# A change to a kernel

A Trainium2 kernel in raw Bass. Each change is traced through the code before it is run; then its result is given, and at the end why.

## The inputs

From the reference program:

~~~python
D_MODEL = 1024
BATCH = 1
SEQ = 256
DEPTH = 1
GRID_W = 64
ATTN_HEADS = 8
HEAD_DIM = 64
ATTN_WIDTH = ATTN_HEADS * HEAD_DIM
WIN_ROWS = 8
WIN_COLS = 16
Q_COLS = 16
BAND_COLS = 2 * WIN_COLS
CONV_WIDTH = D_MODEL - ATTN_WIDTH
CONV_K = 31
IN_WIDTH = 3 * ATTN_WIDTH + 2 * CONV_WIDTH
N_EXPERTS = 16
EC_CAPACITY_FACTOR = 2
EXPERT_FF = 2048
NORM_EPS = 1e-6
CTX_LEN = 256
N_ADA = 6
DIFF_HEADS = 8
DIFF_DH = 64
Q_W = 2 * DIFF_HEADS * DIFF_DH
K_W = 2 * DIFF_HEADS * DIFF_DH
V_W = DIFF_HEADS * 2 * DIFF_DH
ATTN_OUT = V_W
Q_BLK = 128
ROPE_BASE = 10000.0
SGU_CHUNK = 128
SGU_GROUPS = 8
SGU_W = 1024
SGU_GROUP_W = SGU_W // SGU_GROUPS
Z_W = 2 * SGU_W
GATE_W = 2 * D_MODEL
IN_W = Q_W + K_W + V_W + Z_W + GATE_W
PEER_HEADS = 8
PEER_N_KEYS = 128
PEER_N_EXPERTS = PEER_N_KEYS * PEER_N_KEYS
PEER_TOPK = 16
PEER_PK_DIM = 128
PEER_Q_DIM = 2 * PEER_PK_DIM
PEER_BLK = 128
RMS_EPS = 1e-6
_drawn_inputs = setup_inputs
def setup_inputs(seed=0):
    out = dict(first_inputs(seed))
    for name, value in second_inputs(seed + 1).items():
        if name != "x":
            out[name + "_2"] = value
    return out
def setup_inputs(seed=0):
    import zlib
    import numpy as np
    out = dict(_drawn_inputs(seed))
    spreads = {}
    factors = {'rpb': 3.313,
     'conv_ln_g': 3.01,
     'conv_ln_b': 3.164,
     'attn_out_g': 3.298,
     'conv_out_g': 3.202,
     'norm2_g': 4.326,
     'g_pre_mix_2': 6.353,
     'g_post_mix_2': 7.188,
     'g_pre_ffn_2': 2.728,
     'g_post_ffn_2': 8.0,
     'b_gate_2': 8.0,
     'lambda_q1_2': 4.053,
     'lambda_k1_2': 2.784,
     'lambda_q2_2': 8.0,
     'lambda_k2_2': 8.0,
     'subln_g_2': 8.0,
     'sgu_ln_g_2': 8.0,
     'sgu_ln_b_2': 8.0,
     'sgu_b_2': 8.0}
    for name, (base, spread) in spreads.items():
        noise = np.random.default_rng([zlib.crc32(name.encode()), seed]).standard_normal(out[name].shape)
        drawn = base * np.exp(spread * noise) if base else spread * noise
        out[name] = __import__('jax').numpy.asarray(drawn.astype(out[name].dtype))
    for name, factor in factors.items():
        out[name] = (out[name] * factor).astype(out[name].dtype)
    return out
~~~

## The kernel

This version passes the check below. Parts that the changes do not touch are left out, as marked.

~~~python
import concourse.bass as bass
import concourse.mybir as mybir
import numpy as np
F32 = mybir.dt.float32
U32 = mybir.dt.uint32
ALU = mybir.AluOpType
ACT = mybir.ActivationFunctionType
AX = mybir.AxisListType.X
MULT, ADD, SUB, MAX, EQ = ALU.mult, ALU.add, ALU.subtract, ALU.max, ALU.is_equal
STOP = 0
NS = 6
SLOT = 4096
NARENA = 25960
PACK = [
    ("ident", 128), ("g1", 8), ("cw", 124), ("cb", 4), ("c", 8), ("cctx", 8),
    ("ones", 128), ("iota_t", 256), ("iota_p", 2), ("cos", 128), ("sin", 64), ("sel2", 2), ("iota16", 16),
    ("agc", 4), ("cog", 4), ("g2", 8), ("lng", 4), ("lnb", 4),
    ("gpre", 8), ("gpost", 8), ("gpf", 8), ("gpostf", 8), ("bada", 48), ("subln", 1), ("sgub", 8),
    ("wr", 128), ("lam", 256), ("swT", 1024), ("skT", 256),
]
OFF = {}
_o = 0
# ... lines 23 to 25 left out
NPACK = _o
NPACKA = OFF["ones"][0]
class Tok:
    def __init__(self, eng, at):
        self.eng, self.at = eng, at
class Eng:
    def __init__(self, sem):
        self.sem, self.items, self.marked = sem, [], set()
    def __call__(self, f, *a, after=(), **kw):
        self.items.append((flat(after), f, a, kw, None))
        return Tok(self, len(self.items) - 1)
    def dma(self, f, *a, after=(), sem=None, **kw):
        self.items.append((flat(after), f, a, kw, sem))
    def wait(self, *after):
        self.items.append((flat(after), None, (), {}, None))
    def last(self):
        n = len(self.items) - 1
        while n >= 0 and (self.items[n][1] is None or self.items[n][4] is not None):
            n -= 1
        return Tok(self, n) if n >= 0 else None
def flat(x):
    if x is None:
        return []
    if isinstance(x, (list, tuple)):
        if len(x) == 2 and isinstance(x[1], int):
            return [x]
        return [z for y in x for z in flat(y)]
    return [x]
def emit(engines):
# ... lines 55 to 60 left out
    for e, _ in engines:
        n = 0
        for i in range(len(e.items)):
            if i in e.marked:
                n += 1
                value[(id(e), i)] = n
    def run(e, eng):
        seen = {}
        for i, (waits, f, a, kw, sem) in enumerate(e.items):
            need = {}
            for t in waits:
                s, v = (t.eng.sem, value[(id(t.eng), t.at)]) if isinstance(t, Tok) else t
                if v > seen.get(id(s), 0) and v > need.get(id(s), (s, 0))[1]:
                    need[id(s)] = (s, v)
# ... lines 75 to 77 left out
            if f is not None:
                ins = f(*a, **kw)
                if sem is not None:
                    ins.then_inc(sem, 16)
                elif i in e.marked:
                    ins.then_inc(e.sem, 1)
    return run
def build(nc, D, out):
    from contextlib import ExitStack
    ctx = ExitStack()
    with ctx:
        def sem(name):
            return ctx.enter_context(nc.semaphore(name))
        PK = ctx.enter_context(nc.sbuf_tensor("PK", [128, NPACK], F32))
        AR = ctx.enter_context(nc.sbuf_tensor("AR", [128, NARENA + NS * SLOT], F32))
        PS = ctx.enter_context(nc.psum_tensor("PS", [128, 8, 512], F32))
        pe, v, act, pool = nc.tensor, nc.vector, nc.scalar, nc.gpsimd
        T, V, A, G, SP = (Eng(sem(n)) for n in ("s_pe", "s_dve", "s_act", "s_pool", "s_sp"))
        s_pk, s_pkb, s_x, s_bias, s_out = sem("s_pk"), sem("s_pkb"), sem("s_x"), sem("s_bias"), sem("s_out")
        s_slot = [sem(f"s_slot{i}") for i in range(NS)]
        def pk(name):
            o, w = OFF[name]
            return PK[:, o:o + w]
        ident = pk("ident")
        ones = pk("ones")
        lim = [NARENA]
        def ar(off, *shape):
            n = 1
            for s in shape:
                n *= s
            assert off + n <= lim[0], (off, shape)
            t = AR[:, off:off + n]
            if len(shape) == 2:
                return t.rearrange("p (a b) -> p a b", a=shape[0])
            if len(shape) == 3:
                return t.rearrange("p (a b c) -> p a b c", a=shape[0], b=shape[1])
            return t
        ST = {"n": 0, "ids": list(range(NS)), "free": [None] * NS, "filled": [0] * NS}
        def load(src, *shape):
            i = ST["ids"][ST["n"] % len(ST["ids"])]
            ST["n"] += 1
            assert ST["free"][i] != "held"
            n = 1
            for s in shape:
                n *= s
            dst = AR[:, NARENA + i * SLOT:NARENA + i * SLOT + n]
            if len(shape) == 2:
                dst = dst.rearrange("p (a b) -> p a b", a=shape[0])
            if len(shape) == 3:
                dst = dst.rearrange("p (a b c) -> p a b c", a=shape[0], b=shape[1])
            SP.dma(nc.sync.dma_start, dst, src, after=[ST["free"][i]], sem=s_slot[i])
            ST["free"][i] = "held"
            ST["filled"][i] += 16
            return i, dst, (s_slot[i], ST["filled"][i])
        def freed(i, *toks):
            ST["free"][i] = list(toks)
        bank_free = [None] * 8
        turn = {"n": 0, "ids": list(range(8))}
        def bank():
            for _ in turn["ids"]:
                b = turn["ids"][turn["n"] % len(turn["ids"])]
                turn["n"] += 1
                fr = bank_free[b]
                if fr != "held":
                    break
            assert fr != "held"
            bank_free[b] = "held"
            return b, fr
        def fence():
            t = [e.last() for e in (T, V, A, G)]
            for e in (V, A, G):
                e.wait(*t)
        X = ar(0, 2, 1024)
        XN = ar(2048, 2, 1024)
        HT = ar(4096, 8, 256)
        MOD = ar(6144, 48, 2)
        SM = ar(6240, 336)
        smn = {"n": 0}
        W0 = 6576
        def small(n):
            o = smn["n"]
            smn["n"] += n
            assert smn["n"] <= 336
            return SM[:, o:o + n]
        SP.dma(nc.sync.dma_start, X, D["x"].rearrange("(a p) d -> p a d", p=128), sem=s_x)
        SP.dma(nc.sync.dma_start, PK[:, 0:NPACKA], D["pk"][:, 0:NPACKA], sem=s_pk)
        tpk, tpkb, tx = (s_pk, 16), (s_pkb, 16), (s_x, 16)
        def rstd(dst, src, n, eps, after):
            t = V(v.tensor_scalar, dst, src, 1.0 / n, eps, MULT, ADD, after=after)
            t = A(act.activation, dst, dst, ACT.Sqrt, after=[t])
            return V(v.reciprocal, dst, dst, after=[t])
        def row_scale(dst, after, n=1024, eps=1e-6):
            ss = dst
            t = [A(act.activation, XN[:, a, :], X[:, a, :], ACT.Square, accum_out=ss[:, a:a + 1], after=after) for a in range(2)]
            t = rstd(ss, ss, n, eps, t)
            return [V(v.tensor_scalar, XN[:, a, :], X[:, a, :], ss[:, a:a + 1], None, MULT, after=[t]) for a in range(2)]
        def turned1(src, strided, d, scale, bias, after):
            ts = []
            for q in range(2):
                b, fr = bank()
                for jj in range(4):
                    j = 4 * q + jj
                    s = src[:, j::8] if strided else src[:, j * 128:(j + 1) * 128]
                    t = T(pe.transpose, PS[:, b, jj * 128:(jj + 1) * 128], s, ident, after=[after, fr, tpk])
                dq = d[:, 4 * q:4 * q + 4, :]
                p = PS[:, b, :].rearrange("p (j t) -> p j t", j=4)
                if scale is None:
                    t = A(act.copy, dq, p, after=[t])
                else:
                    t = V(v.tensor_tensor, dq, p, scale[:, 4 * q:4 * q + 4].unsqueeze(2).broadcast_to([128, 4, 128]), MULT, after=[t])
                bank_free[b] = t
                if bias is not None:
                    t = V(v.tensor_tensor, dq, dq, bias[:, 4 * q:4 * q + 4].unsqueeze(2).broadcast_to([128, 4, 128]), ADD, after=[t])
                ts.append(t)
            return ts
        def turned(src, strided, dst, scale, bias, after):
            return [turned1(src[:, a, :], strided, dst[:, :, a * 128:(a + 1) * 128], scale, bias, after[a]) for a in range(2)]
        def proj_tok(w, wt, src, a, after):
            b, fr = bank()
            for j in range(8):
                t = T(pe.matmul, PS[:, b, :], src[:, j, a * 128:(a + 1) * 128], w[:, j, :], start=(j == 0), stop=(j == 7),
                      after=[wt, fr, after])
            return b, t
        def proj_feat(w, wt, src, e, after):
            b, fr = bank()
            for q in range(2):
                for j in range(8):
                    t = T(pe.matmul, PS[:, b, q * 256:(q + 1) * 256], w[:, j, (e + q) * 128:(e + q + 1) * 128], src[:, j, :],
                          start=(j == 0), stop=(j == 7), after=[wt, fr, after])
            return b, t
        def finish(src, after):
            SP.dma(nc.sync.dma_start, out.rearrange("(a p) d -> p a d", p=128), src, after=after, sem=s_out)
            SP.wait((s_out, 16))
        o = W0
        QT = ar(o, 4, 256)
        KT = ar(o + 1024, 4, 256)
        VT = ar(o + 2048, 2, 512)
        UP = ar(o + 3072, 4, 286)
        o += 3072 + 1144
        DW = ar(o, 4, 256)
        SQ = ar(o + 1024, 4, 256)
        S1 = ar(o + 2048, 4, 2, 256)
        PT = ar(o + 4096, 2, 2, 256)
        AT = ar(o + 5120, 2, 512)
        MT = ar(o + 6144, 8, 256)
        MR = ar(NARENA - 1280, 1024)
        SCP = ar(NARENA - 256, 8, 32)
        TMPR = ar(o + 9472, 256)
        MX = ar(o + 9728, 32)
        LS = ar(o + 9760, 16)
        BIAS = ar(o + 9776, 8, 512)
        t0 = G(pool.memset, UP, 0.0)
        t1 = G(pool.memset, SCP, 0.0)
        ss1 = small(2)
        tn = row_scale(ss1, [tx])
        th = turned(XN, True, HT, pk("g1"), None, tn)
        def wchunk(name, n, pj):
            w = D[name]
            w = w.rearrange("(p j) n -> p j n", j=8) if pj else w.rearrange("(j p) n -> p j n", p=128)
            return load(w[:, :, n * 512:(n + 1) * 512], 8, 512)
        ia, wa, wta = wchunk("w_in", 3, True)
# ... lines 239 to 261 left out
        for n, dst in ((0, QT), (1, KT)):
# ... lines 263 to 286 left out
        def ada(p):
            ev = []
            for half in range(2):
                n = 2 * p + half
                i, w, wt = wchunk("w_ada_2", n, True)
                b, fr = bank()
                for j in range(8):
                    g = j % 4
                    t = T(pe.matmul, PS[32 * g:32 * g + 32, b, :], SCP[:, j, :], w[:, j, :], start=(j < 4), stop=(j >= 4),
                          after=[wt, fr, tsc], skip_group_check=True)
                freed(i, t)
                te = A(act.copy, MR[:, half * 512:(half + 1) * 512], PS[:, b, :], after=[t, mr_free[0]])
                bank_free[b] = te
                ev.append(te)
            def turn_columns():
                for j in range(8):
                    c = (p * 8 + j) * 2
                    t = T(pe.matmul, PS[:, bM, c:c + 2], MR[:, j::8], pk("sel2"), start=True, stop=True, after=[ev, bank_free[bM], tpkb])
                mr_free[0] = t
                te = V(v.tensor_tensor, MOD[:, p * 8:(p + 1) * 8, :], PS[:, bM, p * 16:(p + 1) * 16].rearrange("p (j i) -> p j i", i=2),
                       pk("bada")[:, p * 8:(p + 1) * 8].unsqueeze(2).broadcast_to([128, 8, 2]), ADD, after=[t])
                tmod.append(te)
                bank_free[bM] = te
            return turn_columns
        cv = {}
        def conv_mean():
            b, fr = bank()
            for j in range(4):
                t = T(pe.matmul, PS[:, b, 0:256], ones, DW[:, j, :], start=(j == 0), stop=(j == 3), after=[tc, fr, tpkb])
            t = V(v.scalar_tensor_tensor, DW, PS[:, b, 0:256].unsqueeze(1).broadcast_to([128, 4, 256]), -1.0 / 512, DW, MULT, ADD, after=[t])
            bank_free[b] = t
            cv["sq"] = A(act.activation, SQ, DW, ACT.Square, after=[t])
# ... lines 319 to 332 left out
        def conv_stat():
            b, fr = bank()
            for a in range(2):
                for j in range(4):
                    t = T(pe.matmul, PS[:, b, a:a + 1], SQ[:, j, a * 128:(a + 1) * 128], ones[:, 0:1], start=(j == 0), stop=(j == 3),
                          after=[cv["sq"], fr])
            t = V(v.tensor_copy, ssc, PS[:, b, 0:2], after=[t])
            bank_free[b] = t
            cv["rstd"] = rstd(ssc, ssc, 512, 1e-6, [t])
# ... lines 342 to 381 left out
        def turn_p(i):
            for h in (2 * i, 2 * i + 1):
                r, rr = h % 4, h % 2
                b, fr = bank()
                for kb in range(2):
                    for a in range(2):
                        t = T(pe.transpose, PS[:, b, kb * 256 + a * 128:kb * 256 + (a + 1) * 128], S1[:, r, a, kb * 128:(kb + 1) * 128],
                              ident, after=[soft[h], fr])
                sfree[r] = t
                t = A(act.copy, PT[:, rr, :, :].rearrange("p a k -> p (a k)"), PS[:, b, :], after=[t, ptfree[rr]])
                bank_free[b] = t
                turnd[h] = t
# ... lines 394 to 426 left out
        cols2()
        out_half(1, ssc, cv["rstd"], cv["mt"])
        turn_p(3)
        values(3)
        ssa = small(2)
        JQ = S1[:, :, :, :].rearrange("p r a k -> p r (a k)")
        tsa = [A(act.activation, JQ[:, a, :], AT[:, a, :], ACT.Square, accum_out=ssa[:, a:a + 1], after=[tat, sfree]) for a in range(2)]
        tma = []
        for a in range(2):
# ... lines 436 to 438 left out
            t = V(v.tensor_tensor, MT[:, 0:4, a * 128:(a + 1) * 128], PS[:, b, :].rearrange("p (j t) -> p j t", j=4),
                  pk("agc").unsqueeze(2).broadcast_to([128, 4, 128]), MULT, after=[t])
            bank_free[b] = t
            tma.append(t)
        tsa = rstd(ssa, ssa, 512, 1e-6, tsa)
        out_half(0, ssa, tsa, tma)
        tX = [tXc[0][0], tXc[0][1], tXc[1][0], tXc[1][1]]
        if STOP == 1:
            finish(X, tX)
        fence()
        KCT = ar(W0, 8, 256)
        VC = ar(W0 + 2048, 2, 1024)
        o = W0 + 4096
        XS = ar(o, 8, 512)
        OH = ar(o + 4096, 2, 512)
        GE = ar(o + 5120, 2, 2, 256)
        SG = ar(o + 6144, 512)
        HID = ar(o + 6656, 512)
        HDT = ar(o + 7168, 4, 128)
        EO = ar(o + 7680, 2, 512)
        o += 8704
        LG = ar(o, 2, 16)
        AFT = ar(o + 32, 2, 256)
        TV = ar(o + 544, 32)
        TI = ar(o + 576, 32).bitcast(U32)
        TF = ar(o + 608, 32)
        BD = ar(o + 640, 16, 32)
        REP = ar(o + 1152, 2, 4, 32)
        IG = ar(o + 1408, 4, 16)
        msk = ar(o + 1472, 2)
        HCT = ar(o + 1536, 8, 256)
        CX = ar(o + 3584, 2, 1024)
        if STOP != 1:
            cols3 = ada(3)
            ss2 = small(2)
            tn = row_scale(ss2, tX)
            th = turned(XN, True, HT, pk("g2"), None, tn)
            wr = pk("wr").rearrange("p (j e) -> p j e", j=8)
            b, fr = bank()
            for a in range(2):
                for j in range(8):
                    t = T(pe.matmul, PS[:, b, a * 16:(a + 1) * 16], HT[:, j, a * 128:(a + 1) * 128], wr[:, j, :], start=(j == 0), stop=(j == 7),
                          after=[th, fr])
            cols3()
            cols4 = ada(4)
            lm = small(4)
            t2 = V(v.tensor_reduce, lm[:, 0:2], PS[:, b, 0:32].rearrange("p (a e) -> p a e", a=2), AX, MAX, after=[t])
            t2 = V(v.tensor_scalar, lm[:, 2:4], lm[:, 0:2], -1.0, None, MULT, after=[t2])
            t3 = [A(act.activation, LG[:, a, :], PS[:, b, a * 16:(a + 1) * 16], ACT.Exp, bias=lm[:, 2 + a:3 + a], accum_out=lm[:, a:a + 1],
                    after=[t2]) for a in range(2)]
            bank_free[b] = t3
# ... lines 490 to 498 left out
            for r in range(4):
                src, dst = AFT[0:16, r % 2, :], AFT[0:16, (r + 1) % 2, :]
                t = V(v.max, TV[0:16, r * 8:r * 8 + 8], src, after=[t])
                ti = V(v.max_index, TI[0:16, r * 8:r * 8 + 8], TV[0:16, r * 8:r * 8 + 8], src, after=[t])
                if r < 3:
                    t = V(v.match_replace, dst, TV[0:16, r * 8:r * 8 + 8], src, -1.0, after=[ti])
            tf = V(v.tensor_copy, TF[0:16, :], TI[0:16, :], after=[ti])
            tb = V(v.tensor_tensor, BD[0:16, :, :], TF[0:16, :].unsqueeze(1).broadcast_to([16, 16, 32]),
                   ident[0:16, 0:16].unsqueeze(2).broadcast_to([16, 16, 32]), MULT, after=[tf])
            tr = [V(v.tensor_copy, REP[0:16, 0, :, :], TF[0:16, :].unsqueeze(1).broadcast_to([16, 4, 32]), after=[tf]),
                  V(v.tensor_copy, REP[0:16, 1, :, :], TV[0:16, :].unsqueeze(1).broadcast_to([16, 4, 32]), after=[tf])]
            b, fr = bank()
            t = T(pe.matmul, PS[:, b, :], ones[0:16, :], BD[0:16, :, :].rearrange("p a b -> p (a b)"), start=True, stop=True, after=[tb, fr])
# ... lines 512 to 524 left out
            for j in range(8):
                b, fr = bank()
                for a in range(2):
                    t = T(pe.matmul, PS[:, b, :], XN[:, a, j::8], OH[:, a, :], start=(a == 0), stop=(a == 1), after=[tn, toh, fr])
                if j % 2:
                    t = A(act.activation, XS[:, j, :], PS[:, b, :], ACT.Copy, scale=pk("g2")[:, j:j + 1], after=[t])
                else:
                    t = V(v.tensor_scalar, XS[:, j, :], PS[:, b, :], pk("g2")[:, j:j + 1], None, MULT, after=[t])
                bank_free[b] = t
                txs.append(t)
            COL = small(64).rearrange("p (q j) -> p q j", q=8)
            lam = small(4)
            lamj = small(128)
            early = {}
            def columns():
# ... lines 540 to 554 left out
            def context():
                ic, CIN, tcin = load(D["ctx"].rearrange("(a p) d -> p a d", p=128), 2, 1024)
                ssx = small(2)
                t = [A(act.activation, CX[:, a, :], CIN[:, a, :], ACT.Square, accum_out=ssx[:, a:a + 1], after=[tcin, tmod]) for a in range(2)]
                t = rstd(ssx, ssx, 1024, 1e-6, t)
                early["cx"] = [V(v.tensor_scalar, CX[:, a, :], CIN[:, a, :], ssx[:, a:a + 1], None, MULT, after=[t]) for a in range(2)]
                freed(ic, early["cx"])
            def context_turned():
                early["hc"] = turned(CX, True, HCT, COL[:, 1, :], COL[:, 6, :], [[x, early["col"]] for x in early["cx"]])
                early["kc"], early["vc"] = [], []
            def context_keys(n):
                i, w, wt = wchunk("w_in_2", 2 + n, True)
                for e in (0, 2):
                    b, t = proj_feat(w, wt, HCT, e, early["hc"])
                    bank_free[b] = te = A(act.copy, KCT[:, 4 * n + e:4 * n + e + 2, :], PS[:, b, :].rearrange("p (a t) -> p a t", a=2), after=[t])
                    early["kc"].append(te)
                freed(i, t)
            def context_values(n):
                i, w, wt = wchunk("w_in_2", 4 + n, True)
                for a in range(2):
                    b, t = proj_tok(w, wt, HCT, a, early["hc"])
                    bank_free[b] = te = A(act.copy, VC[:, a, n * 512:(n + 1) * 512], PS[:, b, :], after=[t])
                    early["vc"].append(te)
                freed(i, t)
            aside = [columns, context, context_turned, lambda: context_keys(0), lambda: context_keys(1), lambda: context_values(0),
                     lambda: context_values(1)]
            YB, BG, BU, BH, BE = [0, 1, 2, 3], 4, 5, 6, 7
            turn["ids"] = [BH, BE]
            first = [bank_free[k] for k in YB]
            hfree = gfree = efree = None
            gef = [None, None]
            eof = [None, None]
            for e in range(16):
                r = e % 2
                for nm, bk in (("w_gate", BG), ("w_up", BU)):
                    for c in range(4):
                        i, w, wt = load(D[nm][e].rearrange("(p j) n -> p j n", j=8)[:, 2 * c:2 * c + 2, :], 2, 2048)
# ... lines 592 to 618 left out
                efree = t2
                te = V(v.tensor_copy, EO[:, r, :], PS[:, BE, :], after=[t2, eof[r]])
                bank_free[BE] = te
                for a in range(2):
                    for dc in range(2):
                        t = T(pe.matmul, PS[:, YB[2 * a + dc], :], GE[:, r, dc, a * 128:(a + 1) * 128], EO[:, r, :], start=(e == 0), stop=(e == 15),
                              after=[tge, te, first], skip_group_check=True)
                gef[r] = eof[r] = t
                if aside:
                    aside.pop(0)()
            t = ty = T.last()
            ifg, FG, tfg = load(D["final_g"].partition_broadcast(128), 1024)
            tX = []
            for a in range(2):
                for dc in range(2):
                    x = X[:, a, dc * 512:(dc + 1) * 512]
                    tt = V(v.tensor_tensor, x, x, PS[:, YB[2 * a + dc], :], ADD, after=[t])
                    bank_free[YB[2 * a + dc]] = tt
                    tX.append(tt)
            ss3 = small(2)
            t = [A(act.activation, XN[:, a, :], X[:, a, :], ACT.Square, accum_out=ss3[:, a:a + 1], after=tX) for a in range(2)]
            t = rstd(ss3, ss3, 1024, 1e-6, t)
            tX = [V(v.scalar_tensor_tensor, X[:, a, :], X[:, a, :], ss3[:, a:a + 1], FG, MULT, MULT, after=[t, tfg]) for a in range(2)]
            freed(ifg, tX)
            if STOP == 2:
                finish(X, tX)
            if STOP == 0 or STOP > 2:
                fence()
                turn["ids"] = list(range(8))
                ST["ids"] = [2, 3, 4, 5]
                lim[0] = NARENA + 2 * SLOT
                tcol, tlam, lamc = early["col"], early["lam"], lam[:, 2:3]
                tkc, tvc = early["kc"], early["vc"]
                o = W0 + 4096
                KX = ar(o, 8, 256)
                VX = ar(o + 2048, 2, 1024)
                QX = ar(o + 4096, 2, 8, 128)
                Y = ar(o + 6144, 2, 1024)
                U = ar(o + 8192, 2, 1024)
                VV = ar(o + 10240, 2, 1024)
                SGT = ar(o + 10240, 8, 256)
                GA = ar(o + 12288, 2, 1024)
                RAW = ar(o + 14336, 2, 512)
                RT = ar(o + 15360, 2, 512)
                TMPG = ar(o + 14336, 2, 1024)
                PP = ar(o + 16384, 2, 2, 512)
                TT = ar(o + 18432, 512)
                AA = ar(o + 18944, 2, 512)
                ATT = ar(o + 19968, 2, 512)
                DM = ar(o + 20992, 16, 8)
                OT = ar(o + 21120, 8, 128)
                YT = ar(o + 22144, 8, 128)
                ss4 = small(2)
                tn = row_scale(ss4, tX)
                th = turned(XN, True, HT, COL[:, 0, :], COL[:, 5, :], [[x, tcol] for x in tn])
                cos = pk("cos").rearrange("p (a d) -> p a d", a=2)
                sin = pk("sin").rearrange("p (a h f) -> p a h f", a=2, h=2)
                rfree = [None, None]
                rn = [0]
                def rope(b, t, a, dst, n):
                    r = rn[0] % 2
                    rn[0] += 1
                    te = A(act.copy, RAW[:, r, :], PS[:, b, :], after=[t, rfree[r]])
# ... lines 682 to 694 left out
                    rfree[r] = [t, res]
                    bank_free[b] = t = A(act.copy, dst[:, 4 * n:4 * n + 4, :], PS[:, b, :].rearrange("p (j t) -> p j t", j=4),
                                         after=[t])
                    return t
                tk, tvx, tq = [], [], []
                pend = []
                def rotate(keep):
                    while len(pend) > keep:
                        q = pend.pop(0)
                        q[5].append(rope(*q[:5]))
                for n in range(2):
# ... lines 706 to 726 left out
                tU, tV = [[], []], [[], []]
                smv = small(8)
                held = {}
                def z_step(n, a):
# ... lines 731 to 744 left out
                def z_norm1():
                    held["rows"] = load(D["rows"].partition_broadcast(128), 2, 1024)
                    held["n1"] = []
                    for a in range(2):
                        m = smv[:, 2 * a:2 * a + 1]
                        t = V(v.tensor_scalar, m, m, smv[:, 2 * a + 1:2 * a + 2], 1.0 / 1024, ADD, MULT, after=tV[a])
                        t = V(v.tensor_scalar, VV[:, a, :], VV[:, a, :], m, None, SUB, after=[t])
                        held["n1"].append(A(act.activation, Y[:, a, :], VV[:, a, :], ACT.Square, accum_out=smv[:, 4 + a:5 + a], after=[t]))
                def z_norm2():
                    held["n2"] = rstd(smv[:, 4:6], smv[:, 4:6], 1024, 1e-5, held["n1"])
                def z_norm3():
                    ir, ROWS, trw = held["rows"]
                    for a in range(2):
                        t = V(v.scalar_tensor_tensor, VV[:, a, :], VV[:, a, :], smv[:, 4 + a:5 + a], ROWS[:, 0, :], MULT, MULT,
                              after=[held["n2"], trw])
                        tvv.append(V(v.tensor_tensor, VV[:, a, :], VV[:, a, :], ROWS[:, 1, :], ADD, after=[t]))
                    freed(ir, tvv)
# ... lines 762 to 776 left out
                def z_turn():
                    held["sgt"] = turned(U, False, SGT, None, None, [[x, held["mix"]] for x in tmx])
                def gate_row(g0):
                    i, row, t = load(D["b_gate_2"][g0:g0 + 1024].partition_broadcast(128), 1024)
                    held["row"] = (i, row, t)
# ... lines 782 to 814 left out
                def branch_s(n, a):
                    if a == 0:
                        held["bs"] = wchunk("w_branch_sgu_2", n, False)
                    i, w, wt = held["bs"]
                    b, t = proj_tok(w, wt, SGT, a, held["sgt"])
                    bank_free[b] = te = V(v.tensor_tensor, Y[:, a, n * 512:(n + 1) * 512], TMPG[:, a, n * 512:(n + 1) * 512], PS[:, b, :], MULT,
                                          after=[t, tgs[a][n]])
                    ty.append(te)
                    held["bt"] = t
                    if a == 1:
                        freed(i, t)
# ... lines 826 to 830 left out
                def filler():
                    while fill:
                        f, *x = fill.pop(0)
                        f(*x)
                        if f in large:
                            return
                OO = XN
                LSUM = small(32)
                SSO = small(16)
# ... lines 840 to 846 left out
                def att_scores(ix):
                    a, h = work[ix]
                    bs = [bank(), bank()]
                    for c, (kk, tkk) in enumerate(((KCT, tkc), (KX, tk))):
                        for q in range(2):
                            b, fr = bs[q]
                            t = T(pe.matmul, PS[:, b, c * 256:(c + 1) * 256], QX[64 * q:64 * q + 64, a, h, :],
                                  kk[64 * q:64 * q + 64, h, :], start=True, stop=True, after=[tkk, tq, fr])
                    st[ix] = bs, t
                def att_exp(ix):
                    r = ix % 2
                    d = DM[:, ix, :]
                    bs, t = st[ix]
                    st[ix] = []
                    for q in range(2):
                        b = bs[q][0]
                        t2 = V(v.tensor_reduce, d[:, q:q + 1], PS[:, b, :], AX, MAX, after=[t])
                        t2 = V(v.tensor_scalar, d[:, 2 + q:3 + q], d[:, q:q + 1], -0.125, None, MULT, after=[t2])
                        te = A(act.activation, PP[:, r, q, :], PS[:, b, :], ACT.Exp, bias=d[:, 2 + q:3 + q], scale=0.125,
                               accum_out=LSUM[:, 2 * ix + q:2 * ix + q + 1], after=[t2, ppfree[r]])
                        bank_free[b] = te
                        st[ix].append(te)
                def att_combine(ix):
                    r = ix % 2
                    ls = LSUM[:, 2 * ix:2 * ix + 2]
                    t = V(v.reciprocal, ls, ls, after=st[ix])
                    t2 = V(v.tensor_scalar, ls[:, 1:2], ls[:, 1:2], lamc, None, MULT, after=[t, tlam])
                    t2 = A(act.activation, TT, PP[:, r, 1, :], ACT.Copy, scale=ls[:, 1:2], after=[t2, ttfree[0]])
                    t = V(v.scalar_tensor_tensor, AA[:, r, :], PP[:, r, 0, :], ls[:, 0:1], TT, MULT, SUB, after=[t2, aafree[r]])
                    ttfree[0] = t
                    ppfree[r] = t
                    st[ix] = t
                def att_turn(ix):
                    r = ix % 2
                    b, fr = bank()
                    for k in range(4):
                        t2 = T(pe.transpose, PS[:, b, k * 128:(k + 1) * 128], AA[:, r, k * 128:(k + 1) * 128], ident, after=[st[ix], fr])
                    aafree[r] = t2
                    t = A(act.copy, ATT[:, r, :], PS[:, b, :], after=[t2, atfree[r]])
                    bank_free[b] = t
                    st[ix] = t
                def att_values(ix):
                    a, h = work[ix]
                    r = ix % 2
                    b, fr = bank()
                    for k in range(4):
                        vv = (VC if k < 2 else VX)[:, k % 2, h * 128:(h + 1) * 128]
                        t = T(pe.matmul, PS[:, b, 0:128], ATT[:, r, k * 128:(k + 1) * 128], vv, start=(k == 0), stop=(k == 3),
                              after=[st[ix], tvc, tvx, fr])
                    atfree[r] = t
                    st[ix] = b, t
                def att_out(ix):
                    a, h = work[ix]
                    b, t = st[ix]
                    oh = OO[:, a, h * 128:(h + 1) * 128]
                    t2 = A(act.copy, oh, PS[:, b, 0:128], after=[t, th])
                    t3 = A(act.activation, PS[:, b, 0:128], PS[:, b, 0:128], ACT.Square, accum_out=SSO[:, a * 8 + h:a * 8 + h + 1], after=[t2])
                    bank_free[b] = t3
                    too[a] += [t2, t3]
                for s in range(10):
                    if s < 8:
                        att_scores(s)
                        att_exp(s)
                    filler()
                    if 1 <= s <= 8:
                        att_combine(s - 1)
                        att_turn(s - 1)
                    filler()
                    if s >= 2:
                        att_values(s - 2)
                        att_out(s - 2)
                DG = ar(o + 10240, 8, 128)
                G1 = ar(o + 11264, 1024)
                G2 = ar(W0, 1024)
                def row_of(dst, col, after):
                    tg_ = [V(v.tensor_scalar, DG[:, j, :], ident, col[:, j:j + 1], None, MULT, after=after) for j in range(8)]
                    d = dst.rearrange("p (q j) -> p j q", j=8)
                    res = []
                    for q in range(2):
                        b, fr = bank()
                        for j in range(4):
                            t = T(pe.matmul, PS[:, b, j * 128:(j + 1) * 128], ones, DG[:, 4 * q + j, :], start=True, stop=True, after=[tg_, fr])
                        t = V(v.tensor_copy, d[:, 4 * q:4 * q + 4, :], PS[:, b, :].rearrange("p (j q) -> p j q", j=4), after=[t])
                        bank_free[b] = t
                        res.append(t)
                    return res
                sub8 = small(8)
                ts8 = V(v.tensor_scalar, sub8, ones[:, 0:8], pk("subln")[:, 0:1], 0.8, MULT, MULT)
                ssy, ss5, ss6 = small(4), small(2), small(2)
                Y2 = U
                at = [{}, {}]
                def heads_norm(a):
                    sso = SSO[:, a * 8:a * 8 + 8]
                    t = rstd(sso, sso, 128, 1e-6, too[a])
                    yield
                    o3 = OO[:, a, :].rearrange("p (h e) -> p h e", h=8)
                    at[a]["on"] = V(v.tensor_tensor, o3, o3, sso.unsqueeze(2).broadcast_to([128, 8, 128]), MULT, after=[t])
                def heads_turn(a):
                    at[a]["ot"] = turned1(OO[:, a, :], False, OT, sub8, None, [at[a]["on"], ts8])
                    at[a]["yy"] = []
                    yield
                def branch_a(n, a):
                    i, w, wt = wchunk("w_branch_attn_2", n, False)
                    b, t = proj_tok(w, wt, OT, 0, at[a]["ot"])
                    freed(i, t)
                    yield
                    g = GA[:, a, n * 512:(n + 1) * 512]
                    bank_free[b] = te = V(v.tensor_tensor, g, g, PS[:, b, :], MULT, after=[t, tga[a]])
                    y = Y[:, a, n * 512:(n + 1) * 512]
                    at[a]["yy"].append(V(v.tensor_tensor, y, y, g, ADD, after=[te, ty]))
                def y_turn(a):
                    at[a]["yt"] = turned1(Y[:, a, :], False, YT, None, None, at[a]["yy"])
                    at[a]["y2"] = []
                    yield
                def out_proj(n, a):
                    i, w, wt = wchunk("w_out_2", n, False)
                    b, t = proj_tok(w, wt, YT, 0, at[a]["yt"])
                    freed(i, t)
                    yield
                    t1 = V(v.tensor_copy, Y2[:, a, n * 512:(n + 1) * 512], PS[:, b, :], after=[t, held["sgt"]])
                    t2 = A(act.activation, PS[:, b, :], PS[:, b, :], ACT.Square, accum_out=ssy[:, 2 * a + n:2 * a + n + 1], after=[t1])
                    bank_free[b] = t2
                    at[a]["y2"] += [t1, t2]
                def update(a):
                    s5, s6 = ss5[:, a:a + 1], ss6[:, a:a + 1]
                    t = V(v.tensor_tensor, s5, ssy[:, 2 * a:2 * a + 1], ssy[:, 2 * a + 1:2 * a + 2], ADD, after=at[a]["y2"])
                    t = rstd(s5, s5, 1024, 1e-6, [t])
                    yield
                    t = V(v.scalar_tensor_tensor, Y2[:, a, :], Y2[:, a, :], s5, G1, MULT, MULT, after=[t, tg1])
                    at[a]["x"] = t = V(v.tensor_tensor, X[:, a, :], X[:, a, :], Y2[:, a, :], ADD, after=[t])
                    at[a]["sq"] = A(act.activation, XN[:, a, :], X[:, a, :], ACT.Square, accum_out=s6, after=[t])
                def ffn_norm(a):
                    s6 = ss6[:, a:a + 1]
                    t = rstd(s6, s6, 1024, 1e-6, [at[a]["sq"]])
                    yield
                    at[a]["xn"] = V(v.tensor_scalar, XN[:, a, :], X[:, a, :], s6, None, MULT, after=[t])
                def ffn_turn(a):
                    at[a]["h"] = turned1(XN[:, a, :], True, HT[:, :, a * 128:(a + 1) * 128], COL[:, 2, :], COL[:, 7, :], [at[a]["xn"], tcol])
                    yield
                def whole(*gs):
                    for g in gs:
                        for _ in g:
                            pass
# ... lines 990 to 1024 left out
            if STOP == 0:
                fence()
                Q1 = o + 4096
                QP = [ar(o + 14336, 16, 128), ar(o, 16, 128)]
                SC = ar(o + 12288, 2, 2, 128)
                CA = ar(o + 12800, 2, 256)
                OA = ar(Q1, 16, 16)
                SV = ar(Q1 + 256, 2, 16)
                IU = ar(Q1 + 288, 2, 16).bitcast(U32)
                IF = ar(Q1 + 320, 2, 16)
                PU = ar(Q1 + 352, 16).bitcast(U32)
                PA = ar(Q1 + 368, 32).bitcast(U32)
                PF = ar(Q1 + 400, 32)
                EF = ar(Q1 + 432, 32)
                RQ = ar(Q1 + 464, 2, 16)
                DI = ar(Q1 + 496, 4, 128)
                BV = ar(o + 6144, 16, 16)
                EI = ar(o + 6400, 16, 16).bitcast(U32)
                DOT = ar(o + 6656, 16, 16)
                WT = ar(o + 6912, 16, 16)
                GT = ar(o + 8192, 16, 16)
                SMX = ar(o + 8448, 16, 4)
                SQP = ar(o + 8512, 2, 256)
                OUTS = ar(o + 2048, 2, 1024)
# ... lines 1049 to 1076 left out
                ACC = [[0, 1], [2, 3]]
                accfree = [None, None]
                def take(a):
                    accfree[a] = [bank_free[k] for k in ACC[a]]
                    assert "held" not in accfree[a]
                    turn["ids"] = list(range(2 * a + 2, 8))
# ... lines 1083 to 1138 left out
                HB = XN
                def back(a):
                    at[a]["hb"] = []
                    d = HB[:, a, :].rearrange("p (q j) -> p j q", j=8)
                    for q in range(2):
                        b, fr = bank()
                        for j in range(4):
                            t = T(pe.transpose, PS[:, b, j * 128:(j + 1) * 128], HT[:, 4 * q + j, a * 128:(a + 1) * 128], ident,
                                  after=[at[a]["h"], fr])
                        t = A(act.copy, d[:, 4 * q:4 * q + 4, :], PS[:, b, :].rearrange("p (j q) -> p j q", j=4), after=[t, at[a]["xn"]])
                        bank_free[b] = t
                        at[a]["hb"].append(t)
                    yield
                rows = {"u": [[], 0, D["peer_u_2"], "u"], "v": [[], 0, D["peer_v_2"], "v"]}
                def more(key, places):
                    bufs = rows[key][0]
                    for off, free in places:
                        bufs.append([AR[:, off:off + 1024], free, sem(f"s_row{off}"), 0])
                def gather(ix, key, k):
                    r = rows[key]
                    c = r[0][r[1] % len(r[0])]
                    r[1] = (r[1] + 1) % len(r[0])
                    c[3] += 16
                    G.dma(pool.indirect_dma_start, out=c[0], out_offset=None, in_=r[2],
                          in_offset=bass.IndirectOffsetOnAxis(ap=EI[:, ix, k:k + 1], axis=0), after=[state[ix][0], c[1]], sem=c[2])
                    return c, (c[2], c[3])
                dn = [0]
                tds = [[] for _ in work]
                def u_step(ix, k):
                    a, h = work[ix]
                    c, tl_ = gather(ix, "u", k)
                    c[1] = V(v.tensor_tensor_reduce, c[0], c[0], HB[:, a, :], 1.0, 0.0, MULT, ADD, DOT[:, ix, k:k + 1], after=[tl_, at[a]["hb"]])
                    tds[ix].append(c[1])
                def weights(ix):
                    sm = SMX[:, ix, :]
                    t = V(v.reciprocal, sm[:, 1:2], sm[:, 1:2], after=[state[ix][1]])
                    t2 = A(act.activation, WT[:, ix, :], DOT[:, ix, :], ACT.Gelu, after=tds[ix])
                    tw = V(v.scalar_tensor_tensor, WT[:, ix, :], GT[:, ix, :], sm[:, 1:2], WT[:, ix, :], MULT, MULT, after=[t, t2])
                    state[ix] = (state[ix][0], tw)
                def v_step(ix, k):
                    a, h = work[ix]
                    c, tl_ = gather(ix, "v", k)
                    d = dn[0] % 4
                    dn[0] += 1
                    t = A(act.activation, DI[:, d, :], ident, ACT.Copy, scale=WT[:, ix, k:k + 1], after=[state[ix][1], difree[d]])
                    for m in range(2):
                        t2 = T(pe.matmul, PS[:, ACC[a][m], :], DI[:, d, :], c[0][:, m * 512:(m + 1) * 512], start=(h == 0 and k == 0),
                               stop=(h == 7 and k == 15), after=[t, tl_, accfree[a]], skip_group_check=True)
                    difree[d] = c[1] = t2
                    return t2
                tg2 = []
                def gain2():
                    tg2.extend(row_of(G2, COL[:, 4, :], [tcol, tg1, at[1]["ot"]]))
                    yield
                def leave(a, t):
                    ssf = SMX[:, a, 2:3]
                    ps = PS[:, ACC[a][0]:ACC[a][1] + 1, :].rearrange("p b n -> p (b n)")
                    sq = QP[a][:, 0:8, :].rearrange("p a t -> p (a t)")
                    t1 = A(act.activation, sq, ps, ACT.Square, accum_out=ssf, after=[t])
                    t1 = rstd(ssf, ssf, 1024, 1e-6, [t1])
                    t1 = V(v.scalar_tensor_tensor, OUTS[:, a, :], ps, ssf, G2, MULT, MULT, after=[t1, tg2])
                    t1 = V(v.tensor_tensor, OUTS[:, a, :], OUTS[:, a, :], X[:, a, :], ADD, after=[t1])
                    for k in ACC[a]:
                        bank_free[k] = t1
                    SP.dma(nc.sync.dma_start, out[a * 128:(a + 1) * 128, :], OUTS[:, a, :], after=[t1], sem=s_out)
                def slot_rows(i):
                    return [(NARENA + i * SLOT + 1024 * k, ST["free"][i]) for k in range(4)]
                def more_a():
                    x = atfree
                    more("u", [(o + 16384, x), (o + 18944, x)])
                    more("v", [(o + 17408, x), (o + 19968, x)])
                    yield
                def more_q():
                    more("u", slot_rows(2))
                    more("v", slot_rows(3))
                    yield
# ... lines 1215 to 1217 left out
                def step():
                    while late:
                        try:
                            next(late[0])
                            return
                        except StopIteration:
                            late.pop(0)
# ... lines 1225 to 1256 left out
        def _(eng):
            run(SP, eng)
        @block.tensor
        def _(eng):
            run(T, eng)
        @block.vector
        def _(eng):
            run(V, eng)
        @block.scalar
        def _(eng):
            run(A, eng)
        @block.gpsimd
        def _(eng):
            run(G, eng)
def pj(a):
    return np.ascontiguousarray(a.reshape(128, 8))
def jp(a):
    return np.ascontiguousarray(a.reshape(-1, 128).T)
def host(inp):
# ... lines 1276 to 1280 left out
    parts["iota_t"] = np.tile(np.arange(256, dtype=f), (128, 1))
# ... lines 1282 to 1294 left out
    parts["iota16"] = np.tile(np.arange(16, dtype=f), (128, 1))
# ... lines 1296 to 1307 left out
    parts["lam"] = np.tile(lam, (128, 1))
# ... lines 1309 to 1331 left out
def kernel(**inputs):
    import concourse.bacc as bacc
    from concourse.bass_utils import run_bass_kernel_spmd
    nc = bacc.Bacc("TRN2", target_bir_lowering=False, num_devices=1)
    arrays = host(inputs)
    D = {k: nc.dram_tensor(f"in_{k}", a.shape, mybir.dt.from_np(a.dtype), kind="ExternalInput").ap() for k, a in arrays.items()}
    out = nc.dram_tensor("out_0", (256, 1024), F32, kind="ExternalOutput").ap()
    build(nc, D, out)
    r = run_bass_kernel_spmd(nc, [{f"in_{k}": a for k, a in arrays.items()}], core_ids=[0])
    return r.results[0]["out_0"].reshape(1, 256, 1024)
~~~

## The check

Each version is built for the chip and then run in the instruction-level simulator with its race detector on. The run must end, and the outputs must be finite and agree with the reference within bounds. A version can fail by a data race, a semaphore race, a deadlock, NaN or inf, wrong values, a read of memory that it has not written, or a refusal by the build. The simulator fills memory that was never written with NaN and refuses most reads of bytes that still belong to an earlier tile. The race detector takes semaphore waits and drains, with what follows from them, as order. Queue order serves between TensorE's matmuls and transposes, except in the row-tile case below; on another engine it does not order a compute instruction's write after an earlier compute instruction's read, whatever the distance. It also counts as data races, when nothing orders them, two engines on one PSUM bank and 32-partition quadrant, reads included; two matmuls from different row tiles of one tiling mode into one bank and quadrant; and two Pool instructions in which different Q7 cores both read or both write the same 16 partitions, the cores being counted from each operand's start partition. A wait on an engine's compute instruction covers its earlier compute instructions. Most reads of SBUF or PSUM bytes last written under another tensor's name are refused, padding included.

## Change 1, to the kernel above

~~~diff
--- before.py
+++ after.py
@@ -94,7 +94,7 @@
         pe, v, act, pool = nc.tensor, nc.vector, nc.scalar, nc.gpsimd
         T, V, A, G, SP = (Eng(sem(n)) for n in ("s_pe", "s_dve", "s_act", "s_pool", "s_sp"))
         s_pk, s_pkb, s_x, s_bias, s_out = sem("s_pk"), sem("s_pkb"), sem("s_x"), sem("s_bias"), sem("s_out")
-        s_slot = [sem(f"s_slot{i}") for i in range(NS)]
+        s_slot = [sem(f"s_slot{i}") for i in range(NS + 2)]
         def pk(name):
             o, w = OFF[name]
             return PK[:, o:o + w]
@@ -112,15 +112,19 @@
             if len(shape) == 3:
                 return t.rearrange("p (a b c) -> p a b c", a=shape[0], b=shape[1])
             return t
-        ST = {"n": 0, "ids": list(range(NS)), "free": [None] * NS, "filled": [0] * NS}
+        ST = {"n": 0, "ids": list(range(NS)), "once": [], "free": [None] * (NS + 2), "filled": [0] * (NS + 2)}
+        place = [NARENA + i * SLOT for i in range(NS)]
         def load(src, *shape):
-            i = ST["ids"][ST["n"] % len(ST["ids"])]
-            ST["n"] += 1
+            if ST["once"]:
+                i = ST["once"].pop(0)
+            else:
+                i = ST["ids"][ST["n"] % len(ST["ids"])]
+                ST["n"] += 1
             assert ST["free"][i] != "held"
             n = 1
             for s in shape:
                 n *= s
-            dst = AR[:, NARENA + i * SLOT:NARENA + i * SLOT + n]
+            dst = AR[:, place[i]:place[i] + n]
             if len(shape) == 2:
                 dst = dst.rearrange("p (a b) -> p a b", a=shape[0])
             if len(shape) == 3:
@@ -147,6 +151,7 @@
             t = [e.last() for e in (T, V, A, G)]
             for e in (V, A, G):
                 e.wait(*t)
+            return t
         X = ar(0, 2, 1024)
         XN = ar(2048, 2, 1024)
         HT = ar(4096, 8, 256)
@@ -166,11 +171,12 @@
             t = V(v.tensor_scalar, dst, src, 1.0 / n, eps, MULT, ADD, after=after)
             t = A(act.activation, dst, dst, ACT.Sqrt, after=[t])
             return V(v.reciprocal, dst, dst, after=[t])
-        def row_scale(dst, after, n=1024, eps=1e-6):
-            ss = dst
-            t = [A(act.activation, XN[:, a, :], X[:, a, :], ACT.Square, accum_out=ss[:, a:a + 1], after=after) for a in range(2)]
-            t = rstd(ss, ss, n, eps, t)
-            return [V(v.tensor_scalar, XN[:, a, :], X[:, a, :], ss[:, a:a + 1], None, MULT, after=[t]) for a in range(2)]
+        def row_scale1(a, ss, after):
+            t = A(act.activation, XN[:, a, :], X[:, a, :], ACT.Square, accum_out=ss, after=after)
+            t = rstd(ss, ss, 1024, 1e-6, [t])
+            return V(v.tensor_scalar, XN[:, a, :], X[:, a, :], ss, None, MULT, after=[t])
+        def row_scale(ss, after):
+            return [row_scale1(a, ss[:, a:a + 1], after) for a in range(2)]
         def turned1(src, strided, d, scale, bias, after):
             ts = []
             for q in range(2):
@@ -445,7 +451,7 @@
         tX = [tXc[0][0], tXc[0][1], tXc[1][0], tXc[1][1]]
         if STOP == 1:
             finish(X, tX)
-        fence()
+        tf = fence()
         KCT = ar(W0, 8, 256)
         VC = ar(W0 + 2048, 2, 1024)
         o = W0 + 4096
@@ -468,6 +474,8 @@
         msk = ar(o + 1472, 2)
         HCT = ar(o + 1536, 8, 256)
         CX = ar(o + 3584, 2, 1024)
+        place += [W0, o + 1536]
+        ST["free"][NS:] = [tf, tf]
         if STOP != 1:
             cols3 = ada(3)
             ss2 = small(2)
@@ -579,6 +587,7 @@
             aside = [columns, context, context_turned, lambda: context_keys(0), lambda: context_keys(1), lambda: context_values(0),
                      lambda: context_values(1)]
             YB, BG, BU, BH, BE = [0, 1, 2, 3], 4, 5, 6, 7
+            ST["once"] = [NS, NS + 1]
             turn["ids"] = [BH, BE]
             first = [bank_free[k] for k in YB]
             hfree = gfree = efree = None
@@ -635,15 +644,19 @@
                     tt = V(v.tensor_tensor, x, x, PS[:, YB[2 * a + dc], :], ADD, after=[t])
                     bank_free[YB[2 * a + dc]] = tt
                     tX.append(tt)
-            ss3 = small(2)
-            t = [A(act.activation, XN[:, a, :], X[:, a, :], ACT.Square, accum_out=ss3[:, a:a + 1], after=tX) for a in range(2)]
-            t = rstd(ss3, ss3, 1024, 1e-6, t)
-            tX = [V(v.scalar_tensor_tensor, X[:, a, :], X[:, a, :], ss3[:, a:a + 1], FG, MULT, MULT, after=[t, tfg]) for a in range(2)]
+            ss3, ss4 = small(2), small(2)
+            tn = []
+            for a in range(2):
+                s3 = ss3[:, a:a + 1]
+                t = A(act.activation, XN[:, a, :], X[:, a, :], ACT.Square, accum_out=s3, after=tX[2 * a:2 * a + 2])
+                t = rstd(s3, s3, 1024, 1e-6, [t])
+                tX[2 * a] = t = V(v.scalar_tensor_tensor, X[:, a, :], X[:, a, :], s3, FG, MULT, MULT, after=[t, tfg])
+                tn.append(row_scale1(a, ss4[:, a:a + 1], [t]))
+            tX = [tX[0], tX[2]]
             freed(ifg, tX)
             if STOP == 2:
                 finish(X, tX)
             if STOP == 0 or STOP > 2:
-                fence()
                 turn["ids"] = list(range(8))
                 ST["ids"] = [2, 3, 4, 5]
                 lim[0] = NARENA + 2 * SLOT
@@ -668,8 +681,6 @@
                 DM = ar(o + 20992, 16, 8)
                 OT = ar(o + 21120, 8, 128)
                 YT = ar(o + 22144, 8, 128)
-                ss4 = small(2)
-                tn = row_scale(ss4, tX)
                 th = turned(XN, True, HT, COL[:, 0, :], COL[:, 5, :], [[x, tcol] for x in tn])
                 cos = pk("cos").rearrange("p (a d) -> p a d", a=2)
                 sin = pk("sin").rearrange("p (a h f) -> p a h f", a=2, h=2)
@@ -906,10 +917,12 @@
                 for s in range(10):
                     if s < 8:
                         att_scores(s)
+                    if 1 <= s <= 8:
+                        att_combine(s - 1)
+                    if s < 8:
                         att_exp(s)
                     filler()
                     if 1 <= s <= 8:
-                        att_combine(s - 1)
                         att_turn(s - 1)
                     filler()
                     if s >= 2:
~~~

### Trace

1. The hunks, in order.
 - `s_slot` grows from 6 to 8 semaphores.
 - `ST` gains `"once"`, and `free` and `filled` get 8 entries. A list `place` holds the slot bases, and `load` takes an index from `once` first.
 - `fence` returns its tokens.
 - `row_scale` is split into `row_scale1` per row half, touching XN, X and a [128,1] cell.
 - The fence before the expert phase is kept in `tf`.
 - `place += [W0, o + 1536]`, with `free[6:]` set to `[tf, tf]`. This touches KCT/VC and HCT/CX in AR.
 - `ST["once"] = [NS, NS + 1]` is set before the expert loop.
 - The norm after the experts runs per half, `ss4` moves up, and the fence between the expert phase and the attention phase goes.
 - The early `ss4`/`tn` lines go from the attention setup.
 - `att_combine(s - 1)` moves between `att_scores(s)` and `att_exp(s)`.

2. Slot addresses. W0 = 6576. At the `place +=` line, `o` has been `W0 + 4096` = 10672 and then `o += 8704` = 19376.
 - Slot 6 starts at 6576 and covers 4096 words, to 10672. That is KCT (6576 to 8624) and VC (8624 to 10672).
 - Slot 7 starts at 20912 and ends at 25008. HCT is 20912 to 22960 and CX is 22960 to 25008.
 - Both fit inside NARENA = 25960.

3. Which loads take them. At `e=0`, the `w_gate` loads `c=0` and `c=1` pop 6 and 7, each `2, 2048` = 4096 words. From `c=2` the ring resumes at its own counter. The semaphore values are 16 on `s_slot[6]` and 16 on `s_slot[7]`, each used once. The counts are sound.

4. Slot 6 against its neighbours. Does anything touch 6576 to 10672 between the fence and this DMA? Printed phase-two buffers begin at 10672, except KCT and VC, which are written from `context_keys(0)` on, the fourth aside. Those copies wait on a TensorE matmul issued after the `e=0` gate matmuls. A wait on that token covers the earlier weight reads, and those reads waited for the DMA. Slot 6 is ordered on both sides.

5. Slot 7 against its neighbours. Does any tile other than HCT and CX lie in 20912 to 25008? `MR = ar(NARENA - 1280, 1024)` starts at 24680 and ends at 25704. The overlap is 24680 to 25008, or 328 words per partition on all 128 partitions. MR belongs to `ada`, which runs after the fence: `cols3 = ada(3)` and `cols4 = ada(4)` are printed.

6. Who uses MR after `tf`. In `ada`, half 0 runs `te = A(act.copy, MR[:, half * 512:(half + 1) * 512], PS[:, b, :], ...)`, which writes words 24680 to 25192 and so covers the overlap. `turn_columns` then reads `MR[:, j::8]` on TensorE, for j from 0 to 7, striding all 1024 words. Both follow the fence, so no token in `tf` covers them.

7. What the original does about this overlap. `context` writes CX with `after=[tcin, tmod]`, and `tmod` collects the VectorE adds that follow each MR read. That wait protects MR from the CX writer. The new slot-7 DMA has only `after=[ST["free"][i]]`, which is `tf`.

8. Could the SP queue supply the order through an earlier wait? SP waits come only from loads.
 - `ada(3)` issues two loads and `ada(4)` two, each waiting for the release of the load six places earlier in the ring.
 - The first load after the fence waits on the sixth-last load before it; the sixth waits on the last load before it. All six therefore wait on releases from before the fence.
 - If `ada(5)` is also issued in the left-out lines, that makes exactly six loads.
 - Then slot 6 waits on `tf`, and slot 7 waits on `tf`.

 So the printed SP waits contain nothing about a TensorE or ScalarE instruction after the fence. Further loads in the left-out lines could move this boundary, but the printed lines show none. The last MR read would need its own token or one that follows it.

9. The timing. SP can issue the slot-7 DMA as soon as the fence tokens are met and its descriptors are queued. Meanwhile the `ada(3)` copy still has to wait for its own weight DMA and eight matmuls. The DMA write of words 24680 to 25008 is unordered with the ScalarE write and with the TensorE reads of them. The Trainium skill (DMA: Bandwidth & Descriptors) says the semaphore wait at the issuing engine is the ordering available to a kernel author. No such wait exists here. Possible consequences are expert 0's gate weights overwritten by MR data, or MOD columns computed from weights.

10. CX against slot 7's own readers. `context` at `e=1` writes CX on ScalarE. The gate activation that reads bank BG would make ScalarE wait for the gate matmuls, but those lines are left out. This place is left undecided and adds nothing to the verdict.

11. The removed fence. KX (10672 up) overlays XS, whose readers are expert matmuls on TensorE. The KX writer is a ScalarE copy in `rope` after later TensorE work. RAW (25008 to 26032) reaches 72 words into ring slot 0, where FG may sit. Its writer waits for a projection matmul; that waits for `th`, which follows `tn`, a VectorE token later than the read of FG in the same half. The second half is covered through its own `tn[1]`, since `th` gathers both. Closed on the printed lines.

12. The per-half norm. `tX[2 * a] = t` for a=0 changes index 0 only, so the slice `tX[2:4]` at a=1 still holds the adds of half 1. `tX = [tX[0], tX[2]]` takes the two scaled halves. `row_scale1` overwrites `XN[:, a, :]` after the X update; the previous TensorE readers of XN precede `ty`, on which the adds waited. Values are unchanged.

13. The moved `att_combine`. At s=1 it reads `st[0]`, set by `att_exp(0)`. It writes AA[0] and TT with their free tokens. `att_scores(1)` holds two banks meanwhile, and combine takes none. At s=8 only combine runs before the filler. The order of `st` use stays valid.

14. Weighing. The unordered DMA into MR's first 328 words follows from the printed addresses and waits, and it occurs early in the expert phase, before any output comparison. Wrong values could also arise, but the race detector would meet the access pair first. The forecast is a data race between the slot-7 weight load and the `ada` use of MR.

Verdict before the run: it fails with a data race (chance of passing: 6 in 100).

### Result

The version failed with a data race.

~~~text
RaceCondition: Single-core race (core 0)
WRITE(AR) without proper synchronization with prior op WRITE(AR) that updates s_slot7 to 16, but this WRITE only waited on s_slot7 >= 0. The prior op is SDMA packets on HWDGE queue of SP (qSPDynamicHW) engines 0,1,2,3,4,5,6,7,8,9,10,11,12,13,14,15 (#24 on engine 0).
Prior Instruction I-92 :  SP DMACopy out=[dt.float32@AR_set+20912:[[50536, 128], [1, 4096]]] in=[dt.float32@in_w_gate_set+4096:[[16384, 128], [1, 4096]]] queue=qSPDynamicHW mode=Copy oob_is_err=True cce_op=AluOpType.bypass single_packet=False ant_dge_precooked=True  update:S[s_slot7]+=16
Current Instruction I-8149 : ACT TensorCopy wait:S[s_pe]>=57 out=[dt.float32@AR_set+24680:[[50536, 128], [1, 512]]] in=[dt.float32@PS_set+512:[[4096, 128], [1, 512]]]  update:S[s_act]++1
~~~

## Trying a fix

Steps 5, 6, 8 and 9 already found it: I-92 fills `AR` from 20912 and updates `s_slot7`, while I-8149, ScalarE's 512-word `MR` copy at 24680, waits only for `s_pe`. The load must follow all `MR` readers, collected in `tmod`; once `columns` has been emitted, that list is complete.

~~~diff
--- before.py
+++ after.py
@@ -564,5 +564,6 @@
                 ic, CIN, tcin = load(D["ctx"].rearrange("(a p) d -> p a d", p=128), 2, 1024)
                 ssx = small(2)
-                t = [A(act.activation, CX[:, a, :], CIN[:, a, :], ACT.Square, accum_out=ssx[:, a:a + 1], after=[tcin, tmod]) for a in range(2)]
+                t = [A(act.activation, CX[:, a, :], CIN[:, a, :], ACT.Square, accum_out=ssx[:, a:a + 1],
+                       after=[tcin, tmod, ST["free"][NS + 1]]) for a in range(2)]
                 t = rstd(ssx, ssx, 1024, 1e-6, t)
                 early["cx"] = [V(v.tensor_scalar, CX[:, a, :], CIN[:, a, :], ssx[:, a:a + 1], None, MULT, after=[t]) for a in range(2)]
@@ -588,5 +589,5 @@
                      lambda: context_values(1)]
             YB, BG, BU, BH, BE = [0, 1, 2, 3], 4, 5, 6, 7
-            ST["once"] = [NS, NS + 1]
+            ST["once"] = [NS]
             turn["ids"] = [BH, BE]
             first = [bank_free[k] for k in YB]
@@ -636,4 +637,7 @@
                 if aside:
                     aside.pop(0)()
+                if e == 0:
+                    ST["free"][NS + 1] = [ST["free"][NS + 1], tmod]
+                    ST["once"] = [NS + 1]
             t = ty = T.last()
             ifg, FG, tfg = load(D["final_g"].partition_broadcast(128), 1024)
~~~

Slot 7 is now filled by expert 1's first gate load, after the fence and after the VectorE adds that follow every `MR` read. `CX` additionally waits for the slot's weight reader, closing the place step 10 left undecided. Both extra slots remain in use, without added memory or semaphores. All awaited work is emitted earlier, so a deadlock is unlikely. The main risk is a hidden race after the removed fence, among left-out lines. Chance of passing: 80 in 100.

The patched version passed the check.

The run bears out that the later load, which waits on `tmod`, closes the reported race; the patched version was not run on a chip. This cures it and keeps both extra slots, but expert 0 loses slot 7. "all `MR` readers, collected in `tmod`" is false: `tmod` holds the VectorE adds that follow them. That the list is complete once `columns` has been emitted was a guess at left-out lines. The added `CX` wait was not tested alone and is not proven necessary.

## Why change 1 failed

The deciding rule comes from the check: a DMA's write and a ScalarE write of the same bytes must be ordered, and here only semaphore waits, direct or through other engines, could order them. In the kernel before the change, weights stayed in the ring beyond `NARENA`, and the `CX` writers, which also overlap `MR`, waited on `tmod`.

A chip would be exposed too: the Trainium skill calls unsynced concurrent access to the same memory a real hazard. If the copy lands after the load and before the gate matmuls read those words, it replaces gate weights. Actual chip damage: not run.

The trace in hindsight. Steps 5, 6, 8 and 9 decided it.

Step 8 is false in "SP waits come only from loads": `leave` also issues `SP.dma` with `after=[t1]`, though later, so the finding stands. Its `ada(5)` count rested on left-out lines.

Step 11 is false in "Closed on the printed lines": the projections that feed `rope`, and the XS readers, are left out, so its waits were assumed.

The first result settles that no left-out wait orders the reported pair. The patched version keeps the removed fence and the moved `att_combine`, so its pass settles steps 11 and 13 for this check. It leaves step 10's doubt open, because it adds a wait to the `CX` writer and fills slot 7 at another time.

To carry over. When a prefetch slot is laid over idle buffers, add up its full extent and compare it with every live buffer, including those addressed from the arena's end. For each overlap, check that the load's wait, or an earlier wait of its issuing engine, covers the earlier uses directly or through other waits, and that later writers are ordered after the slot's readers.
